# A change to a kernel

A Trainium2 kernel in raw Bass. Each change is traced through the code before it is run; then its result is given, and at the end why.

## The inputs

From the reference program:

~~~python
D_MODEL = 1024
BATCH = 1
SEQ = 256
DEPTH = 1
D_MIX = D_MODEL
ATT_HEADS = 8
HEAD_DIM = 64
D_ATT = ATT_HEADS * HEAD_DIM
CONV_GROUPS = 8
D_CONV = D_MIX - D_ATT
CONV_WIDTH = 31
Q_BLOCK = 128
N_EXPERTS = 32
TOP_K = 4
D_FF = 1024
SWIGLU_LIMIT = 7.0
SWIGLU_ALPHA = 1.702
RMS_EPS = 1e-6
LN_EPS = 1e-5
MASK_VALUE = -1e30
D_IN = 3 * D_ATT + ATT_HEADS + 2 * D_CONV
kernel_name = "hybrid_fox_conformer_moe_layer"
_drawn_inputs = setup_inputs
def setup_inputs(seed: int = 0) -> dict:
    key = jax.random.key(seed)
    ks = jax.random.split(key, 20)
    f32 = jnp.float32
    nrm = lambda k, shape, s: jax.random.normal(k, shape, f32) * s
    return {
        "x": nrm(ks[0], (BATCH, SEQ, D_MODEL), 1.0),
        "norm_mix_g": 1.0 + nrm(ks[1], (D_MODEL,), 0.02),
        "w_in": nrm(ks[2], (D_MODEL, D_IN), D_MODEL ** -0.5),
        "b_f": jax.random.uniform(ks[3], (ATT_HEADS,), f32, 1.0, 5.0),
        "b_glu": nrm(ks[4], (2 * D_CONV,), 0.02),
        "w_dw": nrm(ks[5], (CONV_WIDTH, D_CONV), CONV_WIDTH ** -0.5),
        "b_dw": nrm(ks[6], (D_CONV,), 0.02),
        "ln_g": 1.0 + nrm(ks[7], (D_CONV,), 0.02),
        "ln_b": nrm(ks[8], (D_CONV,), 0.02),
        "w_out": nrm(ks[9], (D_MIX, D_MODEL), D_MIX ** -0.5),
        "norm_ffn_g": 1.0 + nrm(ks[10], (D_MODEL,), 0.02),
        "w_router": nrm(ks[11], (D_MODEL, N_EXPERTS), D_MODEL ** -0.5),
        "b_router": nrm(ks[12], (N_EXPERTS,), 0.01),
        "w_gu": nrm(ks[13], (N_EXPERTS, D_MODEL, 2 * D_FF), D_MODEL ** -0.5),
        "b_gu": nrm(ks[14], (N_EXPERTS, 2 * D_FF), 0.02),
        "w_down": nrm(ks[15], (N_EXPERTS, D_FF, D_MODEL), D_FF ** -0.5),
        "b_down": nrm(ks[16], (N_EXPERTS, D_MODEL), 0.02),
        "norm_final_g": 1.0 + nrm(ks[17], (D_MODEL,), 0.02),
    }
def setup_inputs(seed=0):
    import zlib
    import numpy as np
    out = dict(_drawn_inputs(seed))
    spreads = {}
    factors = {'b_gu': 5.555, 'b_down': 6.379, 'norm_final_g': 2.869}
    for name, (base, spread) in spreads.items():
        noise = np.random.default_rng([zlib.crc32(name.encode()), seed]).standard_normal(out[name].shape)
        drawn = base * np.exp(spread * noise) if base else spread * noise
        out[name] = __import__('jax').numpy.asarray(drawn.astype(out[name].dtype))
    for name, factor in factors.items():
        out[name] = (out[name] * factor).astype(out[name].dtype)
    return out
~~~

## The kernel

This version passes the check below. Parts that the changes do not touch are left out, as marked.

~~~python
from contextlib import ExitStack
import concourse.bass as bass
import numpy as np
from concourse import mybir
F32 = mybir.dt.float32
BF16 = mybir.dt.bfloat16
I32 = mybir.dt.int32
U32 = mybir.dt.uint32
ALU = mybir.AluOpType
ACT = mybir.ActivationFunctionType
AX = mybir.AxisListType
P = 128
TOP_K = 4
# ... lines 14 to 19 left out
SENTINEL = 3e38
# ... lines 21 to 23 left out
BLOCK = 512
CAP = 64
def hybrid_layer(nc, x, norm_mix_g, w_in, b_f, b_glu, w_dw, b_dw, ln_g, ln_b, w_out, norm_ffn_g,
                 w_router, b_router, w_gu, b_gu, w_down, b_down, norm_final_g, out):
    _, SEQ, D = x.shape
    HEADS = b_f.shape[0]
# ... lines 30 to 33 left out
    E = w_router.shape[1]
    D_FF = w_down.shape[1]
    TB = SEQ // P
    KB = D // P
    CB = D_CONV // P
    FB = D_FF // P
    HALF = D // 2
# ... lines 41 to 48 left out
    PIECE_SLOT = {"glu_a": 2, "glu_g": 3, "q": 4, "k": 5, "v": 6, "out_conv": 9, "out_att": 10}
# ... lines 50 to 98 left out
    GROUPS = [(0, [0, 1, 2, 3]), (0, [4, 5, 6, 7])] + [(1, [h, h + 1]) for h in range(0, HEADS, 2)]
    with ExitStack() as ctx:
        def sb(name, shape, dt):
            return ctx.enter_context(nc.sbuf_tensor(name, shape, dt))
        def sem(name):
            return ctx.enter_context(nc.semaphore(name))
# ... lines 105 to 107 left out
        def blocks(first, n=1):
            return main[:, first * BLOCK:(first + n) * BLOCK]
# ... lines 110 to 113 left out
        hn = [blocks(6, 2), blocks(10, 2)]
        h_t = [blocks(at, 2).rearrange("p (k t) -> p k t", k=KB) for at in (8, 0)]
# ... lines 116 to 122 left out
        tok_t = blocks(0).rearrange("p (k c) -> p k c", k=KB)
# ... lines 124 to 137 left out
        wf_sb = unit(16)[:, 7 * SEQ:8 * SEQ].rearrange("p (k h) -> p k h", k=KB)
        count_i = unit(16)[:, 6 * SEQ:7 * SEQ].bitcast(I32)
        v_sb = blocks(0, 2).rearrange("p (s n) -> p s n", s=TB)
# ... lines 141 to 143 left out
        channel_sum = ln_s[:, 1, :]
        conv_y = blocks(10, 2).rearrange("p (c t) -> p c t", c=CB)
        att_y = blocks(12, 2).rearrange("p (c t) -> p c t", c=CB)
# ... lines 147 to 152 stand in the diff
        lent = sb("lent", [P, 2, BLOCK], F32)
        bgu_rows = sb("bgu_rows", [P, HALF], F32)
        bgu_wide = spare[:, :]
        assert 4 * E == P
        extra_sel = lent[:, 0, 0:4 * CAP].rearrange("p (u h c) -> p u h c", u=2, h=2)
        gates_t = extra_sel[0:E, :, :, :].rearrange("p u h c -> p (u h c)")
        ident = sb("ident", [P, P], F32)
        ident_b = lent[:, 1, 4 * CAP + P // 2:4 * CAP + P].bitcast(BF16)
        causal = lent[:, 1, 4 * CAP:4 * CAP + P // 2].bitcast(BF16)
        upto = sb("upto", [P, P], BF16)
        ones_b = sb("ones_b", [P, P], BF16)
        mean_w = unit(15)[:, 5 * SEQ - P:5 * SEQ]
        count = sb("count", [P, SEQ], F32)
# ... lines 166 to 172 stand in the diff
        stat = sb("stat", [P, 16], F32)
        amax = lent[:, 1, 456:480].rearrange("p (g n) -> p g n", n=4)
        asum = lent[:, 1, 480:504].rearrange("p (g n) -> p g n", n=4)
        assert len(GROUPS) == 6 and HEADS == 8 and TB * (E + 8 - TOP_K) == 72
        logits = sb("logits", [P, TB, E + 8 - TOP_K], F32)
        others = lent[:, 1, 384:384 + TB * (E + 8 - TOP_K)].rearrange("p (t e) -> p t e", t=TB)
# ... lines 179 to 189 stand in the diff
        weighted = lent[:, 1, 0:4 * CAP].rearrange("p (t c) -> p t c", t=TB)
        resid = ctx.enter_context(nc.psum_tensor("resid", [P, TB, D], F32))
        work = ctx.enter_context(nc.psum_tensor("work", [P, 4, 512], F32))
        GATE_BANK, UP_BANK, TURN_BANK, OUT_BANK = range(4)
        S_BANKS, T_BANK, O_BANK = (2, 3, 1, 2, 1, 2), 3, 0
        def act_bank(n):
            return TURN_BANK if isinstance(n, int) and n < E - 1 else GATE_BANK
        x_in = [sem(f"x_in{t}") for t in range(TB)]
        vecs_in, dw_in, wf_in, bf_in = sem("vecs_in"), sem("dw_in"), sem("wf_in"), sem("bf_in")
        bgu_in, router_in, final_gain_in = sem("bgu_in"), sem("router_in"), sem("final_gain_in")
        bdown_in, decay_in, result_out = sem("bdown_in"), sem("decay_in"), sem("result_out")
        glu_in = [{name: sem(f"{name}_in{half}") for name in PIECES[:2]} for half in range(2)]
        piece_in = {name: sem(f"{name}_in") for name in PIECES[2:]}
        load_full = [sem(f"load_full{s}") for s in range(LOAD_SEMS)]
        units_used, spare_in = sem("units_used"), sem("spare_in")
        up_spare_in, down_spare_in = sem("up_spare_in"), sem("down_spare_in")
        BDOWN_EXPERT = 4
        ident_step, ident_ready, consts_step, consts_ready = sem("ident_step"), sem("ident_ready"), sem("consts_step"), sem("consts_ready")
        count_step, count_ready, aug_zeroed = sem("count_step"), sem("count_ready"), sem("aug_zeroed")
        pads_ready = sem("pads_ready")
        x_squared, x_mean, x_root, x_scale, xn_ready = sem("x_squared"), sem("x_mean"), sem("x_root"), sem("x_scale"), sem("xn_ready")
        vecs_turned, cols_ready, xn_turned, xnt_ready, x_added = sem("vecs_turned"), sem("cols_ready"), sem("xn_turned"), sem("xnt_ready"), sem("x_added")
        xnt_acted, resid_opened = sem("xnt_acted"), sem("resid_opened")
        wf_zeroed, f_sum_ready, f_done, f_copied, taps_turned = sem("wf_zeroed"), sem("f_sum_ready"), sem("f_done"), sem("f_copied"), sem("taps_turned")
        proj_done, proj_copied, u_ready = sem("proj_done"), sem("proj_copied"), sem("u_ready")
        taps_started, tap_done, fg_step, decay_exp, decay_ready = sem("taps_started"), sem("tap_done"), sem("fg_step"), sem("decay_exp"), sem("decay_ready")
        mean_done, centred, squared, squares_summed, var_done, var_ready, root_ready = sem("mean_done"), sem("centred"), sem("squared"), sem("squares_summed"), sem("var_done"), sem("var_ready"), sem("root_ready")
        ln_step, normed, swish_sig, conv_ready = sem("ln_step"), sem("normed"), sem("swish_sig"), sem("conv_ready")
        scores_done, max_step, max_ready, exp_done, sum_step, probs_ready = sem("scores_done"), sem("max_step"), sem("max_ready"), sem("exp_done"), sem("sum_step"), sem("probs_ready")
        probs_turned, probs_t_ready, att_done, att_copied = sem("probs_turned"), sem("probs_t_ready"), sem("att_done"), sem("att_copied")
# ... lines 220 to 229 stand in the diff
        gate_clamped, up_clamped, sig_ready, glu_ready, act_ready = sem("gate_clamped"), sem("up_clamped"), sem("sig_ready"), sem("glu_ready"), sem("act_ready")
        act_turned, act_t_ready, y_ready, scattered = sem("act_turned"), sem("act_t_ready"), sem("y_ready"), sem("scattered")
        y_last, extra_sel_ready, bgu_ready = sem("y_last"), sem("extra_sel_ready"), sem("bgu_ready")
        o_squared, o_mean, o_root, o_scale, result_ready = sem("o_squared"), sem("o_mean"), sem("o_root"), sem("o_scale"), sem("result_ready")
        o_gained, last_ready = sem("o_gained"), sem("last_ready")
        last_half_ready = sem("last_half_ready")
        FIRST = 2
        OPS = TAPS - FIRST + 2
        BANK_OF = {n: (n - 1) % 4 for n in range(1, 10)} | {10: 1, 11: 0}
# ... lines 239 to 245 stand in the diff
            return ring[:, s * SLOT:(s + 1) * SLOT]
        def slot_of_piece(name):
            return chunk(PIECE_SLOT[name])
# ... lines 249 to 263 left out
        def _(sp):
            for t in range(TB):
                sp.dma_start(x_sb[:, t, :], x[0, t * P:(t + 1) * P, :]).then_inc(x_in[t], 16)
            at = 0
            for vec, n in ((norm_mix_g, KB), (b_glu, 2 * CB), (b_dw, CB), (ln_g, CB), (ln_b, CB)):
                sp.dma_start(vec_rows[at:at + n, :], vec.rearrange("(a p) -> a p", p=P)).then_inc(vecs_in, 16)
                at += n
            sp.dma_start(gain_rows, norm_ffn_g.rearrange("(m q) -> m q", q=4 * P)).then_inc(vecs_in, 16)
            sp.dma_start(dw_rows, w_dw).then_inc(dw_in, 16)
            for half in range(2):
                for name in PIECES[:2]:
                    c = PIECE_COLS[name] + 256 * half
                    src = w_in[:, c:c + 256].rearrange("(k p) n -> p k n", p=P)
                    sp.dma_start(piece(name)[:, :, 256 * half:256 * half + 256], src).then_inc(glu_in[half][name], 16)
            for name in PIECES[2:]:
                if name.startswith("out"):
                    first = D_ATT if name == "out_conv" else 0
                    src = w_out[first:first + HALF, :].rearrange("(k p) n -> p k n", p=P)
# ... lines 282 to 284 left out
                sp.dma_start(piece(name), src).then_inc(piece_in[name], 16)
                if name == "q":
                    for h in range(2):
                        sp.dma_start(bgu_wide[2 * E * h:2 * E * (h + 1), :], b_gu.rearrange("e (r n) -> (e r) n", n=D_FF)).then_inc(bgu_in, 16)
            released_slots = {ROWS_SLOT: ((vecs_turned, 1), (taps_turned, 1)),
                        PIECE_SLOT["glu_a"]: ((proj_done, 5),), PIECE_SLOT["glu_g"]: ((proj_done, 5),), PIECE_SLOT["q"]: ((proj_done, 7),),
# ... lines 291 to 297 stand in the diff
                return weight_rows(e, u, size)
            def weight_rows(e, u, size):
                if u < UP_UNITS:
# ... lines 301 to 304 left out
            def ring_rows(first, size, rows):
                return ring[:, unit_at(first) * UNIT:(unit_at(first) + size) * UNIT].rearrange("p (b n) -> p b n", b=rows)
            def load(k):
                for first, size in pieces(k):
                    from_ = rows_of(first, size)
                    sp.dma_start(ring_rows(first, size, from_.shape[1]), from_).then_inc(load_full[k % LOAD_SEMS], 16)
            def load_spare_row(b):
                sp.dma_start(spare_rows[b], rows_of(ROW_SPARE, 1)[:, b, :]).then_inc(spare_in, 16)
            def load_up_spare():
                sp.wait_ge(part_pool, 1)
                sp.wait_ge(logits_done, 1)
                for bank in range(2):
# ... lines 317 to 323 stand in the diff
            for k, (first, size) in enumerate(LOADS):
                if first >= UNITS * E:
# ... lines 326 to 328 left out
                if first >= LAP_END:
                    sp.wait_ge(units_used, used_for(first + size - 1))
                elif first in released:
                    for used in released[first]:
                        sp.wait_ge(*used)
                load(k)
                if first == FIRST_LAP[2 * CONV_SLOT]:
                    sp.wait_ge(bgu_ready, 2)
# ... lines 337 to 341 left out
            sp.wait_ge(units_used, used_for(GAIN_PLACE))
            sp.dma_start(final_gain, norm_final_g.partition_broadcast(P)).then_inc(final_gain_in, 16)
            def extra(e, r, o):
                sp.wait_ge(units_used, o * UNITS + UNITS * E)
                for k, (first, size) in enumerate(LOADS):
                    if first >= UNITS * E:
                        from_ = weight_rows(e, first - UNITS * E, size)
                        sp.dma_start(ring_rows(first, size, from_.shape[1]), from_).then_inc(load_full[k % LOAD_SEMS], 16)
            extras(sp, extra, experts_over(sp))
            for n in range(HALVES):
                t, half = n // 2, slice(n % 2 * HALF, (n % 2 + 1) * HALF)
# ... lines 353 to 359 left out
        def _(pool):
# ... lines 361 to 382 left out
            nc.gpsimd.memset(place[:, :, E:E + 1], 0.0).then_inc(count_ready, 1)
            nc.gpsimd.memset(logits[:, :, E:E + 8 - TOP_K], SENTINEL).then_inc(sentinels_ready, 1)
# ... lines 385 to 394 left out
            pool.wait_ge(aug_zeroed, 3)
            nc.gpsimd.memset(q_aug[96:P, :, :], 0.0).then_inc(aug_zeroed, 1)
# ... lines 397 to 402 stand in the diff
                pool.wait_ge(o_gained, h + 1)
                nc.gpsimd.tensor_scalar(result[:, 0, half], result[:, 0, half], stat[:, 10:11], None, ALU.mult).then_inc(result_ready, 1)
        @block.scalar
        def _(act):
            act.wait_ge(wf_zeroed, 1)
            act.dma_start(wf_sb[:, :, 0:HEADS], w_in[:, F_COL:F_COL + HEADS].rearrange("(k p) n -> p k n", p=P)).then_inc(wf_in, 16)
            act.dma_start(bf_col[:, :], b_f.rearrange("(a b) -> a b", b=1)).then_inc(bf_in, 16)
            def mean_square(src, junk, into, done):
                nc.scalar.activation(junk, src, ACT.Square, accum_out=into).then_inc(done, 1)
            act.wait_ge(ident_ready, 1)
            nc.scalar.activation(stat[:, 15:16], ident[:, 0:1], ACT.Sqrt)
            for t in range(TB):
# ... lines 415 to 417 left out
                nc.scalar.activation(stat[:, 4 + t:5 + t], stat[:, 2 + t:3 + t], ACT.Sqrt).then_inc(x_root, 1)
            act.wait_ge(vecs_turned, 1)
            nc.scalar.activation(cols[:, :], work[:, 3, 0:36], ACT.Copy).then_inc(cols_ready, 1)
# ... lines 421 to 427 left out
            for t in range(TB):
                nc.scalar.activation(resid[:, t, :], x_sb[:, t, :], ACT.Copy).then_inc(x_added, 1)
            act.dma_start(wr_sb[:, :, :].rearrange("p (m b) n -> p m (b n)", b=4), w_router.rearrange("(m p b) n -> p m (b n)", p=P, b=4)).then_inc(router_in, 16)
# ... lines 431 to 472 left out
            for h in range(2):
                rows = slice(2 * E * h, 2 * E * (h + 1))
# ... lines 475 to 491 left out
            def copy_output(qb):
                act.wait_ge(att_done, 2 if qb == 0 else len(GROUPS))
                nc.scalar.activation(att_y[:, :, qb * P:(qb + 1) * P], work[:, O_BANK, :].rearrange("p (k t) -> p k t", k=4),
                                     ACT.Copy).then_inc(att_copied, 1)
# ... lines 496 to 502 left out
            for c in range(CB):
                act.wait_ge(normed, c + 1)
                nc.scalar.activation(ln_tmp[:, c, :], conv_y[:, c, :], ACT.Sigmoid,
                                     bias=cols[:, LN_B + c:LN_B + c + 1]).then_inc(swish_sig, 1)
            copy_values(11)
            exps(2)
            exps(3)
            copy_output(0)
# ... lines 511 to 528 stand in the diff
            act.wait_ge(conv_ready, CB)
            mean_square(hn[0], squares_junk[0], stat[:, 8:9], h_squared)
# ... lines 531 to 544 stand in the diff
                act.wait_ge(gates_turned, 1)
                nc.scalar.activation(gates_t, work[0:E, TURN_BANK, 0:SEQ], ACT.Copy).then_inc(gates_t_ready, 1)
            def load_bdown():
# ... lines 548 to 552 left out
            def copy_act(n):
                act.wait_ge(act_turned, n + 1)
                to = last_act_flat if isinstance(n, int) and n == E - 1 else act_t_flat
                nc.scalar.activation(to, work[:, act_bank(n), :], ACT.Copy).then_inc(act_t_ready, 1)
            def copy_scatter(pair, buffer, rows, scattered_before):
# ... lines 558 to 560 left out
                nc.scalar.activation(scatter_sb[buffer][0:rows, :], work[0:rows, TURN_BANK, 0:TB * P], ACT.Copy).then_inc(scatter_ready, 1)
# ... lines 562 to 597 left out
            for t in range(TB):
                for h in range(2):
                    act.wait_ge(scattered, total * (HALVES * (SEQ // CAP - 1)) + (HALVES * (PAIRS - 1) + 2 * t + h + 1))
# ... lines 601 to 603 left out
                nc.scalar.activation(stat[:, 8 + t:9 + t], stat[:, 6 + t:7 + t], ACT.Sqrt).then_inc(o_root, 1)
# ... lines 605 to 610 left out
        def _(dve):
            V = nc.vector
            def inv_rms(n, src, mid, into, squared_sem, mean_sem, root_sem, scale_sem, roots_before=0):
                dve.wait_ge(squared_sem, n + 1)
                V.tensor_scalar(mid[0], src, 1.0 / D, RMS_EPS, ALU.mult, ALU.add).then_inc(mean_sem, 1)
# ... lines 616 to 618 left out
            def inv_rms_of_halves(n, squared_before, first, second, partial, mid, into, squared_sem, mean_sem, root_sem, scale_sem,
                                  roots_before=0):
                dve.wait_ge(squared_sem, squared_before + 1)
                V.tensor_scalar(partial, first, 1.0 / D, RMS_EPS, ALU.mult, ALU.add).then_inc(mean_sem, 1)
                dve.wait_ge(mean_sem, squared_before + 1)
                dve.wait_ge(squared_sem, squared_before + 2)
                V.tensor_scalar(mid[0], second, 1.0 / D, partial, ALU.mult, ALU.add).then_inc(mean_sem, 1)
                dve.wait_ge(root_sem, n + 1 + roots_before)
# ... lines 627 to 633 stand in the diff
                V.tensor_scalar(xn[:, t, :], x_sb[:, t, :], stat[:, 6 + t:7 + t], None, ALU.mult).then_inc(xn_ready, 1)
            dve.wait_ge(cols_ready, 1)
            for n in (0, 2, 3):
                t, g = n // 2, n % 2
                dve.wait_ge(xn_turned, n + 1)
                V.tensor_tensor(xn_t[:, 4 * g:4 * g + 4, t * P:(t + 1) * P], work[:, n, :].rearrange("p (k t) -> p k t", k=4),
                                cols[:, G_MIX + 4 * g:G_MIX + 4 * g + 4].unsqueeze(2).to_broadcast([P, 4, P]),
                                ALU.mult).then_inc(xnt_ready, 1)
            dve.wait_ge(proj_copied, 1)
            V.scalar_tensor_tensor(fg[:, 1, :], fg[:, 0, :], -1.0, fg[:, 0, :], ALU.mult, ALU.min).then_inc(fg_step, 1)
            dve.wait_ge(decay_exp, 1)
            V.tensor_scalar(fg[:, 3, :], fg[:, 2, :], 1.0, None, ALU.add).then_inc(fg_step, 1)
            dve.wait_ge(decay_exp, 2)
            V.scalar_tensor_tensor(fg[:, 5, :], fg[:, 0, :], 0.0, fg[:, 4, :], ALU.min, ALU.subtract).then_inc(fg_step, 1)
            V.memset(fg[:, 1, :], 1.0).then_inc(fg_step, 1)
            dve.wait_ge(fg_step, 4)
            V.tensor_tensor_scan(fg[:, 4, :], fg[:, 1, :], fg[:, 5, :], 0.0, ALU.mult, ALU.add).then_inc(fg_step, 1)
            dve.wait_ge(fg_step, 5)
            V.tensor_scalar(fg[:, 2, :], fg[:, 4, :], 1.0 / SCALE, None, ALU.mult).then_inc(decay_ready, 1)
            V.tensor_scalar(fg[:, 3, :], fg[:, 4, :], -1.0 / SCALE, None, ALU.mult).then_inc(decay_ready, 1)
# ... lines 654 to 709 left out
            V.tensor_tensor(channel_sum, ln_tmp[:, 0, :], ln_tmp[:, 1, :], ALU.add).then_inc(squares_summed, 1)
            normalise(1)
            dve.wait_ge(var_done, 1)
            V.tensor_scalar(ln_s[:, 0, :], work[:, LN_BANK, SEQ:2 * SEQ], LN_EPS, None, ALU.add).then_inc(var_ready, 1)
# ... lines 714 to 716 left out
            for c in range(CB):
                V.scalar_tensor_tensor(conv_y[:, c, :], conv_y[:, c, :], cols[:, LN_G + c:LN_G + c + 1], ln_s[:, 0, :],
                                       ALU.mult, ALU.mult).then_inc(normed, 1)
            copy_turned(0)
            for c in range(CB):
                dve.wait_ge(swish_sig, c + 1)
                V.scalar_tensor_tensor(conv_y[:, c, :], conv_y[:, c, :], cols[:, LN_B + c:LN_B + c + 1], ln_tmp[:, c, :],
                                       ALU.add, ALU.mult).then_inc(conv_ready, 1)
            row_max(2)
            copy_turned(1)
            for g in range(3, len(GROUPS) + 2):
                if g < len(GROUPS):
                    row_max(g)
                if g <= len(GROUPS):
# ... lines 731 to 733 left out
            steps = [0]
            def then(ins):
                steps[0] += 1
# ... lines 737 to 744 stand in the diff
            def less_first_part(t, cut, casts):
                dve.wait_ge(part_act, casts)
                V.scalar_tensor_tensor(hn[t][:, cut], hn[t][:, cut], stat[:, 14 + t:15 + t], hn_parts[t][0][:, cut],
                                       ALU.mult, ALU.subtract).then_inc(part_dve, 1)
            def third_part(t, cut, casts):
# ... lines 750 to 804 stand in the diff
                dve.wait_ge(gathered, g)
                for t in range(TB):
                    done = V.tensor_scalar(select[:, t, :], count[:, bass.ds(r * CAP, CAP)], place[:, t, bass.ds(e, 1)], None,
                                           ALU.is_equal)
                done.then_inc(select_ready, 1)
            def weigh_tokens(e, r, parity, turned_before):
                if turned_before is not None:
                    dve.wait_ge(weighted_turned, turned_before)
                for t in range(TB):
                    done = V.tensor_scalar(weighted[:, t, parity * CAP:(parity + 1) * CAP], count[:, bass.ds(r * CAP, CAP)],
                                           place[:, t, bass.ds(e, 1)], gates[:, t, bass.ds(e, 1)], ALU.is_equal, ALU.mult)
                done.then_inc(weighted_ready, 1)
            def expert_pass(n, used):
# ... lines 818 to 822 left out
                V.tensor_tensor(sig_h, sig_h, gate_h, ALU.mult).then_inc(glu_ready, 1)
                dve.wait_ge(glu_ready, n + 1)
# ... lines 825 to 840 stand in the diff
                .then_inc(gates_ready, 1)
            dve.wait_ge(gates_ready, 1)
            then(V.tensor_scalar(over_f[0], work[0:1, TURN_BANK, TB * E:TB * E + E], float(CAP), None, ALU.is_gt))
            then(V.memset(over_f[3], 1.0))
            then(V.tensor_tensor_scan(over_f[1], over_f[3], over_f[0], 0.0, ALU.mult, ALU.add))
            then(V.tensor_tensor(over_f[2], over_f[1], over_f[0], ALU.subtract))
            then(V.tensor_copy(over[:, 0, :], over_f[0]))
            then(V.tensor_copy(over[:, 1, :], over_f[2]))
            V.tensor_copy(over_all[:, :], over_f[1][:, E - 1:E]).then_inc(over_ready, 1)
# ... lines 850 to 875 left out
            def gained(t, h):
                half = slice(h * HALF, (h + 1) * HALF)
# ... lines 878 to 894 left out
        def _(pe):
            def mm(out_, lhsT, rhs, start, stop):
                return nc.tensor.matmul(out_, lhsT, rhs, start=start, stop=stop, skip_group_check=True)
# ... lines 898 to 1006 left out
            def project(name, t, h, blocks=range(4)):
                for kb in blocks:
                    last = mm(resid[:, t, h * HALF:(h + 1) * HALF],
                              (conv_y if name == "out_conv" else att_y)[:, kb, t * P:(t + 1) * P],
                              piece(name)[:, kb, h * HALF:(h + 1) * HALF], False, False)
                return last
# ... lines 1013 to 1045 left out
            def fill_in(count_):
                for _ in range(count_):
# ... lines 1048 to 1051 left out
                    if (name, t, h) == ("out_att", 0, 1):
                        last.then_inc(h_done, 1)
                    if (name, t, h) == ("out_conv", 1, 1):
                        last.then_inc(conv_added, 1)
# ... lines 1056 to 1069 left out
            weigh_values(5)
            def turn_h(t, g):
                if t == 0:
# ... lines 1073 to 1106 stand in the diff
                        row = 2 * E * h + 2 * e + bank
                        mm(work[CAP * h:CAP * (h + 1), bank, :], ident[:, row:row + 1].to_broadcast([P, CAP]), bgu_rows[:, :], True, False)
            pe.wait_ge(bgu_ready, 2)
            bias(0, (GATE_BANK,))
            pe.wait_ge(chosen_ready, 1)
            for t in range(TB):
                for s in range(t + 1):
                    mm(work[:, TURN_BANK, t * E:(t + 1) * E], (upto if s == t else ones_b)[:, :], chosen_b[:, s, :], s == 0, s == t)
# ... lines 1115 to 1149 left out
                    pe.wait_ge(load_full[k % LOAD_SEMS], landed(k) if o is None else o * 16 + landed(k))
            def extra_bias(e, o):
                pe.wait_ge(extra_sel_ready, o + 1)
# ... lines 1153 to 1160 stand in the diff
                        for h in range(2):
                            columns_ = up_spare[bank] if n == UP_SPARE else unit(unit_at(n))[:, bank * D_FF:(bank + 1) * D_FF]
                            w = columns_.rearrange("p (j h b) -> p h j b", h=2, b=4)[:, h, :, :]
                            to = work[CAP * h:CAP * (h + 1), bank, :].rearrange("p (j b) -> p j b", b=4)
                            last = mm(to, tok_t[:, kb, :], w, False, kb == KB - 1)
# ... lines 1166 to 1192 left out
            def expert(e):
# ... lines 1194 to 1207 left out
                    pe.wait_ge(scatter_ready, pair)
                    scatter(before, parity, 0)
                turn_act(e)
# ... lines 1211 to 1217 stand in the diff
                    turn_weights()
                if e == BDOWN_EXPERT - 1:
                    pe.wait_ge(scatter_ready, pair + 1)
                    turn_gates()
            def last_expert(e):
# ... lines 1223 to 1228 left out
                turn_weights()
                scatter(before, 1, 1)
                down(e - 1, e - 1, between=lambda: turn_act(e))
# ... lines 1232 to 1242 stand in the diff
                last.then_inc(gathered, 1)
            gather_first()
            for e in range(E - 1):
# ... lines 1246 to 1283 left out
~~~

## The check

Each version is built for the chip and then run in the instruction-level simulator with its race detector on. The run must end, and the outputs must be finite and agree with the reference within bounds. A version can fail by a data race, a semaphore race, a deadlock, NaN or inf, wrong values, a read of memory that it has not written, or a refusal by the build. The simulator fills memory that was never written with NaN and refuses most reads of bytes that still belong to an earlier tile.

## Change 1, to the kernel above

~~~diff
--- before.py
+++ after.py
@@ -147,6 +147,7 @@
         conv_odd = blocks(12, 2).rearrange("p (c t) -> p c t", c=CB)
         early_probs = blocks(12, 2).rearrange("p (b n) -> p b n", b=2)
         hn_parts = [[blocks(n).bitcast(BF16) for n in at] for at in ((14, 15, 2), (3, 4, 5))]
+        scaled_half = blocks(5)
         squares_junk = [blocks(14, 2), blocks(3, 2)]
         y_sb = [[blocks(9), blocks(10)], [blocks(12), blocks(13)]]
         final_gain = unit(unit_at(GAIN_PLACE))[:, 0:D]
@@ -166,7 +167,10 @@
         cols = sb("cols", [P, 36], F32)
         dw_cols = unit(16)[:, 6 * SEQ:6 * SEQ + CB * TAPS].rearrange("p (c j) -> p c j", c=CB)
         G_MIX, B_A, B_G, B_DW, LN_G, LN_B, G_FFN = 0, 8, 12, 16, 20, 24, 28
-        f_sum = lent[:, 1, 504:504 + HEADS]
+        tile_sum = lent[:, 0, 0:E]
+        f_sum = tile_sum[:, 0:HEADS]
+        route_parts = lent[:, 1, 0:TB * P].rearrange("p (t n) -> p t n", t=TB)
+        assert 4 * E == P
         bf_col = sb("bf_col", [HEADS, 1], F32)
         wr_sb = lent[:, 0, 4 * CAP:4 * CAP + KB * E].rearrange("p (k e) -> p k e", k=KB)
         br_row = sb("br_row", [P, E], F32)
@@ -179,11 +183,11 @@
         top8 = sb("top8", [P, TB, 8], F32)
         weights = sb("weights", [P, TB, E], F32)
         top_s = sb("top_s", [P, 2, TB], F32)
-        chosen = sb("chosen", [P, TB, E], F32)
+        over_rows = sb("over_rows", [1, TB, E], F32)
         chosen_b = sb("chosen_b", [P, TB, E], BF16)
         gates = sb("gates", [P, TB, E], F32)
         place = sb("place", [P, TB, E + 1], F32)
-        over_f = [kept[0:1, t, :] for kept in (weights, chosen) for t in range(TB)]
+        over_f = [kept[0:1, t, :] for kept in (weights, over_rows) for t in range(TB)]
         over = sb("over", [1, 2, E], I32)
         over_all = sb("over_all", [1, 1], I32)
         select = sb("select", [P, TB, CAP], BF16)
@@ -220,10 +224,10 @@
         conv_added, h_done, h_copied, h_squared, h_mean, h_root, h_scale = sem("conv_added"), sem("h_done"), sem("h_copied"), sem("h_squared"), sem("h_mean"), sem("h_root"), sem("h_scale")
         h1_copied, h_turned, ht_ready = sem("h1_copied"), sem("h_turned"), sem("ht_ready")
         part_act, part_dve, part_pool, part_last = sem("part_act"), sem("part_dve"), sem("part_pool"), sem("part_last")
-        logits_done = sem("logits_done")
+        logits_done, route_done, route_copied, part_rest = sem("logits_done"), sem("route_done"), [sem(f"route_copied{t}") for t in range(TB)], sem("part_rest")
         top_step, top_diff, top_exp, gates_ready = sem("top_step"), sem("top_diff"), sem("top_exp"), sem("gates_ready")
         sentinels_ready, choice_step = sem("sentinels_ready"), sem("choice_step")
-        choice_ready, chosen_ready = sem("choice_ready"), sem("chosen_ready")
+        chosen_ready = sem("chosen_ready")
         places_done, gates_turned, gates_t_ready, place_ready, over_ready = sem("places_done"), sem("gates_turned"), sem("gates_t_ready"), sem("place_ready"), sem("over_ready")
         select_ready, gathered, tok_t_ready = sem("select_ready"), sem("gathered"), sem("tok_t_ready")
         weighted_ready, weighted_turned, scatter_ready = sem("weighted_ready"), sem("weighted_turned"), sem("scatter_ready")
@@ -239,7 +243,9 @@
         LN_BANK = 2
         HALVES = 2 * TB
         HT_BANKS = ((1, 2), (0, 1))
-        LOGITS_BANKS = (3, 2)
+        LOGITS_BANKS, SUM_AT = (3, 2), 256
+        TOP_AT = 8 - TOP_K
+        H1_CUTS = [slice(0, 2 * P), slice(HALF, D), slice(2 * P, HALF)]
         def piece(name):
             return slot_of_piece(name).rearrange("p (k n) -> p k n", k=4 if name.startswith("out") else KB)
         def chunk(s):
@@ -291,7 +297,7 @@
                         PIECE_SLOT["k"]: ((proj_done, 9),), PIECE_SLOT["v"]: ((proj_done, 11),),
                         CONV_SLOT: ((proj_done, 11), (conv_ready, CB)),
                         KEYS_SLOT: ((tap_done, CB * OPS), (decay_in, 32), (scores_done, len(GROUPS))),
-                        PIECE_SLOT["out_conv"]: ((conv_added, 1),), PIECE_SLOT["out_att"]: ((h_done, 3),)}
+                        PIECE_SLOT["out_conv"]: ((conv_added, 1),), PIECE_SLOT["out_att"]: ((h_done, 4),)}
             released = {FIRST_LAP[2 * slot]: used for slot, used in released_slots.items()}
             def rows_of(first, size):
                 e, u = SEQUENCE[first]
@@ -317,7 +323,7 @@
                     sp.dma_start(up_spare[bank], rows_of(UP_SPARE, 1)[:, 0, bank * D_FF:(bank + 1) * D_FF]).then_inc(up_spare_in, 16)
             def load_down_spare():
                 row = rows_of(DOWN_SPARE, 1)
-                sp.wait_ge(choice_ready, 1)
+                sp.wait_ge(chosen_ready, 1)
                 sp.dma_start(lent[:, :, :].rearrange("p h n -> p (h n)"), row[:, 1, :]).then_inc(down_spare_in, 16)
                 sp.wait_ge(part_last, 2)
                 sp.dma_start(blocks(10, 2), row[:, 0, :]).then_inc(down_spare_in, 16)
@@ -397,6 +403,13 @@
             pool.wait_ge(aug_zeroed, 4)
             pool.wait_ge(part_act, 2)
             nc.gpsimd.tensor_tensor(hn_parts[0][2], hn[0], hn_parts[0][1], ALU.subtract).then_inc(part_pool, 1)
+            second = slice(HALF, D)
+            pool.wait_ge(h_scale, 2)
+            pool.wait_ge(probs_t_ready, len(GROUPS))
+            nc.gpsimd.tensor_scalar(scaled_half, hn[1][:, second], stat[:, 15:16], None, ALU.mult).then_inc(part_rest, 1)
+            pool.wait_ge(part_rest, 1)
+            pool.wait_ge(part_act, 4)
+            nc.gpsimd.tensor_tensor(hn[1][:, second], scaled_half, hn_parts[1][0][:, second], ALU.subtract).then_inc(part_rest, 1)
             pool.wait_ge(o_scale, 1)
             for h in range(2):
                 half = slice(h * HALF, (h + 1) * HALF)
@@ -511,18 +524,20 @@
             for g in range(4, len(GROUPS)):
                 exps(g)
             def root_h(t):
-                act.wait_ge(h_mean, 1 if t == 0 else 3)
+                act.wait_ge(h_mean, 1 if t == 0 else 4)
                 nc.scalar.activation(stat[:, 12 + t:13 + t], stat[:, 10 + t:11 + t], ACT.Sqrt).then_inc(h_root, 1)
-            def square_h1(half):
-                act.wait_ge(h1_copied, half + 1)
-                cut = slice(half * HALF, (half + 1) * HALF)
-                mean_square(hn[1][:, cut], squares_junk[1][:, cut], (stat[:, 9:10], stat[:, 0:1])[half],
-                            h_squared)
+            def square_h1(n):
+                act.wait_ge(h1_copied, n + 1)
+                cut = H1_CUTS[n]
+                mean_square(hn[1][:, cut], squares_junk[1][:, cut], (stat[:, 9:10], stat[:, 0:1], stat[:, 2:3])[n], h_squared)
+            def copy_route(t):
+                act.wait_ge(route_done, t + 1)
+                nc.scalar.activation(route_parts[:, t, :], work[:, LOGITS_BANKS[t], 0:P], ACT.Copy).then_inc(route_copied[t], 1)
             def cast_first_part(t, cut):
                 act.wait_ge(h_scale, t + 1)
                 nc.scalar.activation(hn_parts[t][0][:, cut], hn[t][:, cut], ACT.Copy, scale=stat[:, 14 + t:15 + t]).then_inc(part_act, 1)
-            def cast_second_part(t, cut, rests):
-                act.wait_ge(part_dve, rests)
+            def cast_second_part(t, cut, rest, rests):
+                act.wait_ge(rest, rests)
                 nc.scalar.activation(hn_parts[t][1][:, cut], hn[t][:, cut], ACT.Copy).then_inc(part_act, 1)
             whole, halves = slice(0, D), (slice(0, HALF), slice(HALF, D))
             act.wait_ge(h_copied, 1)
@@ -531,14 +546,15 @@
             copy_output(1)
             root_h(0)
             cast_first_part(0, whole)
-            cast_second_part(0, whole, 1)
-            square_h1(0)
-            square_h1(1)
+            cast_second_part(0, whole, part_dve, 1)
+            for n in range(3):
+                square_h1(n)
             root_h(1)
+            copy_route(0)
             cast_first_part(1, halves[0])
             cast_first_part(1, halves[1])
-            cast_second_part(1, halves[0], 2)
-            cast_second_part(1, halves[1], 3)
+            cast_second_part(1, halves[0], part_dve, 2)
+            cast_second_part(1, halves[1], part_rest, 2)
             act.wait_ge(top_diff, 1)
             nc.scalar.activation(weights[:, :, :], weights[:, :, :], ACT.Exp).then_inc(top_exp, 1)
             def copy_gates():
@@ -627,7 +643,7 @@
                 V.reciprocal(into, mid[1]).then_inc(scale_sem, 1)
                 dve.wait_ge(scale_sem, n + 1)
             dve.wait_ge(ident_ready, 1)
-            V.tensor_reduce(f_sum[:, :], ident[:, :].rearrange("p (i h) -> p h i", i=4)[:, 0:HEADS, :], AX.X, ALU.add).then_inc(f_sum_ready, 1)
+            V.tensor_reduce(tile_sum, ident[:, :].rearrange("p (i h) -> p h i", i=4), AX.X, ALU.add).then_inc(f_sum_ready, 1)
             for t in range(TB):
                 inv_rms(t, stat[:, t:t + 1], (stat[:, 2 + t:3 + t], stat[:, 4 + t:5 + t]), stat[:, 6 + t:7 + t],
                         x_squared, x_mean, x_root, x_scale)
@@ -737,8 +753,8 @@
                 ins.then_inc(top_step, 1)
                 dve.wait_ge(top_step, steps[0])
             dve.wait_ge(router_in, 32)
-            def copy_h_turned(t, g):
-                dve.wait_ge(h_turned, 2 * t + g + 1)
+            def copy_h_turned(t, g, turned):
+                dve.wait_ge(h_turned, turned)
                 V.tensor_tensor(h_t[t][:, 4 * g:4 * g + 4, :], work[:, HT_BANKS[t][g], :].rearrange("p (k t) -> p k t", k=4),
                                 cols[:, G_FFN + 4 * g:G_FFN + 4 * g + 4].unsqueeze(2).to_broadcast([P, 4, P]),
                                 ALU.mult).then_inc(ht_ready, 1)
@@ -750,55 +766,65 @@
                 dve.wait_ge(part_act, casts)
                 V.tensor_tensor(hn_parts[t][2][:, cut], hn[t][:, cut], hn_parts[t][1][:, cut], ALU.subtract).then_inc(part_last, 1)
             whole, halves = slice(0, D), (slice(0, HALF), slice(HALF, D))
+            def scale_logits(t):
+                dve.wait_ge(logits_done, t + 1)
+                V.scalar_tensor_tensor(logits[:, t, 0:E], work[:, LOGITS_BANKS[t], SUM_AT:SUM_AT + E], stat[:, 14 + t:15 + t], br_row[:, :],
+                                       ALU.mult, ALU.add).then_inc(choice_step, 1)
+            def find_largest(t, scaled):
+                dve.wait_ge(choice_step, scaled)
+                V.max(out=top8[:, t, :], in_=logits[:, t, :]).then_inc(choice_step, 1)
+            def strike_largest(t, found):
+                dve.wait_ge(choice_step, found)
+                V.match_replace(out=others[:, t, :], in_to_replace=top8[:, t, :], in_values=logits[:, t, :], imm_value=-SENTINEL)\
+                    .then_inc(choice_step, 1)
             def choose():
-                for t in range(TB):
-                    dve.wait_ge(logits_done, t + 1)
-                    V.scalar_tensor_tensor(logits[:, t, 0:E], work[:, LOGITS_BANKS[t], 0:E], stat[:, 14 + t:15 + t], br_row[:, :],
-                                           ALU.mult, ALU.add).then_inc(choice_step, 1)
-                for t in range(TB):
-                    dve.wait_ge(choice_step, t + 1)
-                    V.max(out=top8[:, t, :], in_=logits[:, t, 0:E]).then_inc(choice_step, 1)
-                dve.wait_ge(choice_step, 2 * TB)
-                V.memset(top8[:, :, TOP_K:8], SENTINEL).then_inc(choice_step, 1)
-                dve.wait_ge(choice_step, 2 * TB + 1)
                 dve.wait_ge(sentinels_ready, 1)
-                for t in range(TB):
-                    V.match_replace(out=others[:, t, :], in_to_replace=top8[:, t, :], in_values=logits[:, t, :], imm_value=-SENTINEL)\
-                        .then_inc(choice_step, 1)
-                dve.wait_ge(choice_step, 3 * TB + 1)
+                scale_logits(0)
+                find_largest(0, 1)
+                scale_logits(1)
+                strike_largest(0, 2)
+                find_largest(1, 3)
+                strike_largest(1, 5)
+                dve.wait_ge(choice_step, 6)
                 V.tensor_tensor(chosen_b[:, :, :], others[:, :, 0:E], logits[:, :, 0:E], ALU.not_equal).then_inc(chosen_ready, 1)
-                less_first_part(1, halves[1], 4)
-                V.tensor_tensor(chosen[:, :, :], others[:, :, 0:E], logits[:, :, 0:E], ALU.not_equal).then_inc(choice_ready, 1)
-                V.tensor_tensor(weights[:, :, :], logits[:, :, 0:E], top8[:, :, 0:1].to_broadcast([P, TB, E]), ALU.subtract)\
-                    .then_inc(top_diff, 1)
-                dve.wait_ge(choice_ready, 1)
+                less_first_part(1, halves[0], 3)
+                dve.wait_ge(chosen_ready, 1)
             def neighbours(view):
                 return view.rearrange("p (m j b) -> p m b j", j=P, b=4)
             def interleaved(view):
                 return view.rearrange("p (m b j) -> p m b j", j=P, b=4)
             dve.wait_ge(h_done, 1)
             V.tensor_copy(interleaved(hn[0]), neighbours(resid[:, 0, :])).then_inc(h_copied, 1)
-            copy_h_turned(0, 0)
-            copy_h_turned(0, 1)
+            copy_h_turned(0, 0, 1)
+            copy_h_turned(0, 1, 2)
             inv_rms(0, stat[:, 8:9], (stat[:, 10:11], stat[:, 12:13]), stat[:, 14:15], h_squared, h_mean, h_root, h_scale)
             less_first_part(0, whole, 1)
-            for half in (slice(0, HALF), slice(HALF, D)):
-                dve.wait_ge(h_done, 2 + half.start // HALF)
-                V.tensor_copy(interleaved(hn[1][:, half]), neighbours(resid[:, 1, half])).then_inc(h1_copied, 1)
-            copy_h_turned(1, 0)
+            def copy_quarter(q):
+                dve.wait_ge(h_done, 2 + 2 * q)
+                V.tensor_copy(hn[1][:, H1_CUTS[2 * q]].rearrange("p (b j) -> p b j", j=P),
+                              resid[:, 1, 0:HALF].rearrange("p (j b) -> p b j", b=4)[:, 2 * q:2 * q + 2, :]).then_inc(h1_copied, 1)
+            copy_quarter(0)
             dve.wait_ge(h_squared, 2)
             V.tensor_scalar(stat[:, 1:2], stat[:, 9:10], 1.0 / D, RMS_EPS, ALU.mult, ALU.add).then_inc(h_mean, 1)
+            dve.wait_ge(h_done, 3)
+            V.tensor_copy(interleaved(hn[1][:, halves[1]]), neighbours(resid[:, 1, halves[1]])).then_inc(h1_copied, 1)
             dve.wait_ge(h_mean, 2)
             dve.wait_ge(h_squared, 3)
-            V.tensor_scalar(stat[:, 11:12], stat[:, 0:1], 1.0 / D, stat[:, 1:2], ALU.mult, ALU.add).then_inc(h_mean, 1)
-            copy_h_turned(1, 1)
+            V.tensor_scalar(stat[:, 3:4], stat[:, 0:1], 1.0 / D, stat[:, 1:2], ALU.mult, ALU.add).then_inc(h_mean, 1)
+            copy_quarter(1)
+            copy_h_turned(1, 1, 3)
+            dve.wait_ge(h_mean, 3)
+            dve.wait_ge(h_squared, 4)
+            V.tensor_scalar(stat[:, 11:12], stat[:, 2:3], 1.0 / D, stat[:, 3:4], ALU.mult, ALU.add).then_inc(h_mean, 1)
+            copy_h_turned(1, 0, 4)
             dve.wait_ge(h_root, 2)
             V.reciprocal(stat[:, 15:16], stat[:, 13:14]).then_inc(h_scale, 1)
+            dve.wait_ge(route_done, 2)
+            V.tensor_copy(route_parts[:, 1, :], work[:, LOGITS_BANKS[1], 0:P]).then_inc(route_copied[1], 1)
             dve.wait_ge(h_scale, 2)
-            less_first_part(1, halves[0], 3)
             choose()
             dve.wait_ge(places_done, 1)
-            V.tensor_tensor(place[:, :, 0:E], work[:, TURN_BANK, 0:TB * E].rearrange("p (t e) -> p t e", t=TB), chosen[:, :, :],
+            V.tensor_tensor(place[:, :, 0:E], work[:, TURN_BANK, 0:TB * E].rearrange("p (t e) -> p t e", t=TB), chosen_b[:, :, :],
                             ALU.mult).then_inc(place_ready, 1)
             dve.wait_ge(place_ready, 1)
             def select_tokens(e, r, g):
@@ -825,16 +851,21 @@
                 dve.wait_ge(up_clamped, n + 1)
                 V.scalar_tensor_tensor(gate_h.rearrange("p (b j) -> p j b", b=4), up_h.rearrange("p (j b) -> p j b", b=4), 1.0,
                                        sig_h.rearrange("p (j b) -> p j b", b=4), ALU.add, ALU.mult).then_inc(act_ready, 1)
-            def copy_tokens(g):
+            def copy_tokens(g, rows=slice(0, KB)):
                 dve.wait_ge(gathered, g + 1)
-                V.tensor_tensor(tok_t, work[:, OUT_BANK, :].rearrange("p (k c) -> p k c", k=KB),
-                                cols[:, G_FFN:G_FFN + KB].unsqueeze(2).to_broadcast([P, KB, CAP]), ALU.mult).then_inc(tok_t_ready, 1)
+                V.tensor_tensor(tok_t[:, rows, :], work[:, OUT_BANK, :].rearrange("p (k c) -> p k c", k=KB)[:, rows, :],
+                                cols[:, G_FFN + rows.start:G_FFN + rows.stop].unsqueeze(2).to_broadcast([P, rows.stop - rows.start, CAP]),
+                                ALU.mult).then_inc(tok_t_ready, 1)
             select_tokens(0, 0, 0)
+            dve.wait_ge(part_rest, 2)
             third_part(1, halves[0], 5)
             third_part(1, halves[1], 6)
-            copy_tokens(0)
+            V.tensor_tensor(weights[:, :, :], logits[:, :, 0:E], top8[:, :, TOP_AT:TOP_AT + 1].to_broadcast([P, TB, E]), ALU.subtract)\
+                .then_inc(top_diff, 1)
+            copy_tokens(0, slice(0, KB // 2))
+            copy_tokens(0, slice(KB // 2, KB))
             dve.wait_ge(top_exp, 1)
-            then(V.tensor_tensor(weights[:, :, :], weights[:, :, :], chosen[:, :, :], ALU.mult))
+            then(V.tensor_tensor(weights[:, :, :], weights[:, :, :], chosen_b[:, :, :], ALU.mult))
             then(V.reduce_sum(top_s[:, 0, :], weights[:, :, :], AX.X))
             then(V.reciprocal(top_s[:, 1, :], top_s[:, 0, :]))
             V.tensor_tensor(gates[:, :, :], weights[:, :, :], top_s[:, 1, :].unsqueeze(2).to_broadcast([P, TB, E]), ALU.mult)\
@@ -1073,34 +1104,46 @@
                     pe.wait_ge(h_copied, 1)
                     pe.wait_ge(exp_done, len(GROUPS))
                 else:
-                    pe.wait_ge(h1_copied, g + 1)
-                    if g > 0:
-                        pe.wait_ge(ht_ready, 1)
+                    pe.wait_ge(h1_copied, 2)
+                    pe.wait_ge(ht_ready, 2)
                 for j in range(4):
+                    if (t, g, j) == (1, 0, 2):
+                        pe.wait_ge(h1_copied, 3)
                     last = nc.tensor.transpose(work[:, HT_BANKS[t][g], j * P:(j + 1) * P], hn[t][:, (4 * g + j) * P:(4 * g + j + 1) * P],
                                                ident[:, :])
                 last.then_inc(h_turned, 1)
             def route(t, blocks):
                 for kb in blocks:
-                    last = mm(work[:, LOGITS_BANKS[t], 0:E], h_t[t][:, kb, :], wr_sb[:, kb, :], kb == 0, kb == KB - 1)
+                    i = kb % 4
+                    last = mm(work[E * i:E * (i + 1), LOGITS_BANKS[t], 0:P], wr_sb[:, kb, :], h_t[t][:, kb, :], (kb < 4) == (t == 0), (kb < 4) == (t == 1))
                 return last
+            def add_routes(t):
+                pe.wait_ge(route_copied[t], 1)
+                mm(work[:, LOGITS_BANKS[t], SUM_AT:SUM_AT + E], route_parts[:, t, :], tile_sum, True, True).then_inc(logits_done, 1)
+            def project_quarter(q):
+                for kb in range(4):
+                    last = mm(resid[:, 1, 0:HALF].rearrange("p (j b) -> p j b", b=4)[:, :, 2 * q:2 * q + 2], att_y[:, kb, P:2 * P],
+                              piece("out_att")[:, kb, 0:HALF].rearrange("p (j b) -> p j b", b=4)[:, :, 2 * q:2 * q + 2], False, False)
+                last.then_inc(h_done, 1)
             turn_h(0, 0)
             turn_h(0, 1)
             fill_in(1)
             pe.wait_ge(att_copied, 2)
-            project("out_att", 1, 0).then_inc(h_done, 1)
+            project_quarter(0)
             project("out_att", 1, 1).then_inc(h_done, 1)
+            pe.wait_ge(h1_copied, 1)
+            project_quarter(1)
+            turn_h(1, 1)
             turn_h(1, 0)
             pe.wait_ge(router_in, 32)
-            pe.wait_ge(ht_ready, 2)
             pe.wait_ge(probs_t_ready, len(GROUPS))
-            route(0, range(0, KB // 2))
-            turn_h(1, 1)
-            route(0, range(KB // 2, KB)).then_inc(logits_done, 1)
+            route(0, range(0, KB)).then_inc(route_done, 1)
             pe.wait_ge(ht_ready, 3)
-            route(1, range(0, KB // 2))
+            route(1, range(KB // 2, KB))
             pe.wait_ge(ht_ready, 4)
-            route(1, range(KB // 2, KB)).then_inc(logits_done, 1)
+            route(1, range(0, KB // 2)).then_inc(route_done, 1)
+            add_routes(0)
+            add_routes(1)
             def bias(e, banks=(GATE_BANK, UP_BANK)):
                 for bank in banks:
                     for h in range(2):
@@ -1153,8 +1196,11 @@
                 for bank in (GATE_BANK, UP_BANK):
                     mm(work[:, bank, :], extra_sel[:, bank, :, :].rearrange("p h c -> p (h c)"), bgu_rows[:, :], True, False)
             def up(g, e, o=None):
-                pe.wait_ge(tok_t_ready, g + 1)
+                if not (isinstance(g, int) and g == 0):
+                    pe.wait_ge(tok_t_ready, g + 2)
                 for kb in range(KB):
+                    if isinstance(g, int) and g == 0 and kb % (KB // 2) == 0:
+                        pe.wait_ge(tok_t_ready, 1 + kb // (KB // 2))
                     n = PLACE[e, kb]
                     arrived_unit(n, o)
                     for bank in (GATE_BANK, UP_BANK):
@@ -1211,7 +1257,7 @@
                 if e > 1:
                     scatter(before, parity, 1)
                 if e < E - 2:
-                    pe.wait_ge(tok_t_ready, e + 2)
+                    pe.wait_ge(tok_t_ready, e + 3)
                     down(e, e)
                 if parity == 1:
                     pe.wait_ge(weighted_ready, e + 1)
@@ -1232,11 +1278,11 @@
                 down(e, e)
             def gather_first():
                 pe.wait_ge(select_ready, 1)
-                pe.wait_ge(part_pool, 1)
-                pe.wait_ge(part_act, 6)
                 for n in range(3 * TB):
-                    if n == 3 * TB - 1:
-                        pe.wait_ge(part_last, 2)
+                    if n == 2:
+                        pe.wait_ge(part_pool, 1)
+                    if n >= 3:
+                        pe.wait_ge(*((part_act, 4), (part_act, 6), (part_last, 2))[n - 3])
                     for kb in range(KB):
                         last = mm(work[:, OUT_BANK, kb * CAP:(kb + 1) * CAP], hn_parts[n // 3][n % 3][:, kb * P:(kb + 1) * P],
                                   select[:, n // 3, :], n == 0 and kb == 0, n == 3 * TB - 1)
~~~

### Trace

1. The diff in order.
- `scaled_half = blocks(5)`, the same bytes as `hn_parts[1][2]`.
- `tile_sum = lent[:, 0, 0:E]`; `f_sum` moves into it. `route_parts = lent[:, 1, 0:256]`.
- `chosen` goes; `over_rows` [1, TB, E] arrives; `over_f[2:4]` use it.
- Semaphores: `route_done`, `route_copied[2]`, `part_rest` added, `choice_ready` removed.
- `SUM_AT` 256, `TOP_AT` 4, `H1_CUTS`. The `out_att` release goes to `h_done` 4. `load_down_spare` waits on `chosen_ready`.
- Pool gains two ops. ScalarE: three squares, `copy_route(0)`, a changed second cast. VectorE: `choose`, quarter copies, split `copy_tokens`. TensorE: reordered `turn_h`, column-tiled `route`, `add_routes`, new waits in `up`, `down` and `gather_first`.

2. What does `tile_sum` hold? `ident` viewed `"p (i h) -> p h i", i=4` and reduced over i gives `tile_sum[p, h] = 1` iff p mod 32 = h. `f_sum` is its first 8 columns, the same values as before. Bytes: `lent[:,0,0:32]` lies below `wr_sb`, which starts at 256. `extra_sel` and `gates_t` overlap it; `gates_t` is written by ScalarE at `turn_gates`, at expert 3, after routing. The old `f_sum` in the other half was likewise live until its last use. Of the other `lent` views, `amax`/`asum` at 456 to 503, `others` at 384 to 455 and `causal` at 256 to 319 are all in half 1. No overlap.

3. `route_parts` is `lent[:,1,0:256]`, sharing with `weighted` at 0:256. `weighted` is first written by `weigh_tokens`, after gates. `causal` and `ident_b` start at 256. Whether an unprinted view lives in 0:256 cannot be seen.

4. Routing arithmetic. `mm(work[E*i:E*(i+1), bank, 0:P], wr_sb[:, kb, :], h_t[...])`: out [32, 128], lhsT [128, 32], rhs [128, 128]. Output starts at partition 0/32/64/96, a legal column tile. Each quadrant i gets kb = i and i+4. For t=0 the order is 0..7, start for kb<4, stop for kb≥4. For t=1 the order is 4..7 then 0..3; start is `(kb<4) == False`, true for kb≥4; stop for kb<4. `first_mm` clears bank × written quadrant, so the four groups stay apart. Then `add_routes`: lhsT `route_parts[:, t, :]` [128 parts, 128], rhs `tile_sum` [128, 32]; out[token, e] = sum over i of parts[32i+e, token]. Correct. Target columns 256:288 in the same bank, start True: bits are cleared but data at 0:128 stays, and it was already copied. `scale_logits` reads `SUM_AT`. Correct.

5. PSUM bank conflicts in routing. Banks (3, 2). t=0: ScalarE reads bank 3 after `route_done` 1, while TensorE writes route(1) in bank 2; `HT_BANKS` are 1,2 and 0,1. Is bank 2 free for route(1)? It held `HT_BANKS[0][1]`, read by VectorE in `copy_h_turned(0,1)`, `ht_ready` 2; TensorE waits `ht_ready` 3. Bank 3: it held T_BANK uses; TensorE waits `probs_t_ready` 6. VectorE reads bank 2 for route_parts 1 after `route_done` 2. `add_routes(0)` writes bank 3 after `route_copied[0]`; `add_routes(1)` writes bank 2 after `route_copied[1]`. Closed.

6. `h_t` and `turn_h(1, *)`. `turn_h(1,1)` first, into `HT_BANKS[1][1]` = 1, after `h1_copied` 2 and `ht_ready` 2 (bank 1 was t=0 g=0). It reads hn[1] columns 512 to 1023, written by the second `h1_copied`. `turn_h(1,0)` targets bank 0; j=0,1 read columns 0 to 255, quarter 0; at j=2 it waits `h1_copied` 3. Bank 0 was O_BANK; att_copied 2 is waited for earlier. VectorE: `copy_h_turned(1,1,3)` then `(1,0,4)`: `h_turned` 3 is (1,1), 4 is (1,0). route(1, 4..7) waits `ht_ready` 3, good.
`h_t[1]` is blocks(0,2), where `v_sb` lies, ordered by attention; TensorE waited `att_copied` 2.

7. `project_quarter`: out `[:, :, 2q:2q+2]` of "(j b)" with b=4: columns 4j+2q..+1, rhs same. Shape [128,128,2]; matches. Quarter copy: dest `H1_CUTS[2*q]`: q=0 gives slice(0,256), q=1 gives slice(256,512). Dest as "p (b j)" is [P,2,128]; source `"p (j b) -> p b j"` sliced `[:, 2q:2q+2, :]`. hn[b*128+j] = resid[4j+b], the interleaving. Correct. Race: quarter 0's copy reads resid t=1 first bank, and `project_quarter(1)` writes that bank; TensorE waits `h1_copied` 1. In between it projects half 1, another bank. `copy_quarter(0)` waits `h_done` 2, `copy_quarter(1)` 4, the half copy 3. `h_done` counts: 1 from out_att 0, 2, 3, 4. `released` 4 is right.
Does anything else read resid t=1 half 0 on ScalarE? None printed.

8. Sums of squares. `square_h1(0)` covers 0:256 into 9, (1) covers 512: into 0, (2) covers 256:512 into 2. Means: `stat 1`, then `3`, then `11`; `h_mean` 2, 3, 4. h_mean 1 is tile 0; root_h(1) waits 4. `stat` 2, 3 belonged to x's root chain, long done. Is there a semaphore count problem? `h_squared` reaches 4; VectorE waits 2,3,4. Order in VectorE: `dve.wait_ge(h_squared,2)` precedes the half copy; ScalarE's `square_h1(0)` needs only `h1_copied` 1 and `part_dve` 1, already issued. No cycle. Junk `blocks(3,2)` = blocks 3,4 = `hn_parts[1][0..1]`; same queue ScalarE cast follows the junk. ScalarE on ScalarE write-after-write is not awaited directly, but `h_scale` 2 depends on `h_squared` 4. Closed.

9. Pool: `scaled_half` = blocks 5, written after `h_scale` 2, `probs_t_ready` 6. It reads hn[1] second half; `stat[15]`. It then waits `part_rest` 1 and `part_act` 4. ScalarE casts: 1,2 for tile 0, 3 half 0, 4 half 1. The Pool write of hn[1][second] follows: readers of it are ScalarE cast 4 (waited), TensorE transposes of it (done, since `h_scale` 2 chains through VectorE's `copy_h_turned(1,1)`, h_turned 3), ScalarE squares (done). Block 5's earlier owner: likely a probs area, covered by the `h_scale` 2 and `probs_t_ready` 6 waits; the left-out lines are not visible. `hn_parts[1][2]` halves[1] is written by VectorE `third_part` after `part_rest` 2, which is past Pool's read of `scaled_half`. Block 5 as BF16 spans 1024 columns; same bytes, fine. `third_part(1, halves[0], 5)` also follows `part_rest` 2. Closed.

10. ScalarE `cast_second_part(1, halves[1], part_rest, 2)`: reads hn after Pool. `part_dve` 2 is `less_first_part(1, halves[0], 3)` inside `choose`. ScalarE waits `part_dve` 2 before the top_diff wait; VectorE reaches it after logits. `copy_route(0)` is before the casts; it needs `route_done` 1, needing `probs_t_ready`, `ht_ready` 2. No cycle. Pool's following `o_scale` wait is later work.

11. `choose`: `find_largest` runs V.max over `logits[:, t, :]`, 36 columns with four SENTINELs, so top8 = 4 sentinels + top 4. match_replace strikes both. `TOP_AT` 4 is the largest logit. Counters: scale0=1, max0=2, then scale1 (no wait), strike waits 2; is 2 possibly reached by scale1 without max0? Same VectorE queue is strict FIFO and completes in order; scale1=3, strike0=4, max1=5; `find_largest(1,3)`, `strike(1,5)`, final 6. In order counts match. `others` struck sentinels are at columns 32..35. chosen_b uses 0:E, exact 0/1.

12. `load_down_spare` overwrites all of `lent` after `chosen_ready`. Last readers of `lent`: `others` by the chosen_b op, which itself increments `chosen_ready`; `wr_sb`, `tile_sum`, `route_parts` by matmuls before logits_done. Previously `chosen` reread `others`; that is gone. The strike order is safe. But `weighted` and others come later, as before.

13. `top_diff` now after third parts, with ScalarE waiting behind casts 5,6; no cycle. `weights` were read previously nowhere else. `over_rows` has one partition and separate memory, written first by `then(V.memset(over_f[3]))`; `over_f[2]` after. Mixed dtype `chosen_b` as a second operand is legal.

14. `tok_t_ready` counts: copy_tokens(0) now gives 2, each later 1, so g+2; `down` e+3 is tokens e+1, was e+2: consistent. `up` for g=0 waits 1 at kb=0, 2 at kb=4. For a non-int g (extras), g+2 applies. `gathered` is waited twice at 1, harmless. Unprinted waits on `tok_t_ready` (last_expert) may exist and would be lower by one; not visible.

15. `gather_first`: n=0,1 need hn_parts[0][0], [0][1]; the removed waits leave these covered by VectorE's chain (`select_ready` follows `less_first_part(1)` waiting `part_act` 3, so casts 1 and 2 ended). n=2 waits part_pool. n=3 waits part_act 4, n=4 6, n=5 part_last 2. OUT_BANK 3 holds logits of t=0, read by VectorE before select. Closed.

16. Weighed: the riskiest access is Pool's in-place rewrite of hn[1]'s second half through block 5, closed by `part_act` 4 and `part_rest` 2. The remaining risk sits in left-out lines that use `lent` or `tok_t_ready`. The forecast is a pass.

Verdict before the run: it passes the check (chance of passing: 77 in 100).

### Result

The version passed the check. It also gave the right result on a Trainium2 chip.

## Why change 1 passed

A near version failed with a data race:

~~~text
PsumBankConflict: PSUM bank conflict (core 0): DVE READ(resid) and the earlier PE WRITE(resid) both use PSUM bank 3, partitions 0-31, and nothing orders them: the earlier instruction is PE instruction #322 and engine DVE is only synchronized with PE instructions through #318.
Prior Instruction I-2595 :  PE Matmult out=[dt.float32@resid_set+1538:[[2048, 128], [4, 128], [1, 2]]] in=[dt.float32@ring_set+44546:[[45056, 128], [4, 128], [1, 2]], dt.float32@main_set+7040:[[8192, 128], [1, 128]]] start_tensor_calc=False stop_tensor_calc=False tile_size=(128, 128) tile_position=(0, 0)  update:S[h_done]++1
[cut]
~~~

From that version to this one (the hunks that bear on the fault; 4 others are left out):

~~~diff
--- before.py
+++ after.py
@@ -246,5 +246,5 @@
         LOGITS_BANKS, SUM_AT = (3, 2), 256
         TOP_AT = 8 - TOP_K
-        H1_CUTS = [slice(0, HALF), slice(HALF, HALF + 2 * P), slice(HALF + 2 * P, D)]
+        H1_CUTS = [slice(0, 2 * P), slice(HALF, D), slice(2 * P, HALF)]
         def piece(name):
             return slot_of_piece(name).rearrange("p (k n) -> p k n", k=4 if name.startswith("out") else KB)
@@ -796,30 +796,30 @@
             dve.wait_ge(h_done, 1)
             V.tensor_copy(interleaved(hn[0]), neighbours(resid[:, 0, :])).then_inc(h_copied, 1)
-            copy_h_turned(0, 0)
-            copy_h_turned(0, 1)
+            copy_h_turned(0, 0, 1)
+            copy_h_turned(0, 1, 2)
             inv_rms(0, stat[:, 8:9], (stat[:, 10:11], stat[:, 12:13]), stat[:, 14:15], h_squared, h_mean, h_root, h_scale)
             less_first_part(0, whole, 1)
-            dve.wait_ge(h_done, 2)
-            V.tensor_copy(interleaved(hn[1][:, halves[0]]), neighbours(resid[:, 1, halves[0]])).then_inc(h1_copied, 1)
             def copy_quarter(q):
-                dve.wait_ge(h_done, 3 + q)
-                V.tensor_copy(hn[1][:, H1_CUTS[1 + q]].rearrange("p (b j) -> p b j", j=P),
-                              resid[:, 1, HALF:D].rearrange("p (j b) -> p b j", b=4)[:, 2 * q:2 * q + 2, :]).then_inc(h1_copied, 1)
+                dve.wait_ge(h_done, 2 + 2 * q)
+                V.tensor_copy(hn[1][:, H1_CUTS[2 * q]].rearrange("p (b j) -> p b j", j=P),
+                              resid[:, 1, 0:HALF].rearrange("p (j b) -> p b j", b=4)[:, 2 * q:2 * q + 2, :]).then_inc(h1_copied, 1)
             copy_quarter(0)
             dve.wait_ge(h_squared, 2)
             V.tensor_scalar(stat[:, 1:2], stat[:, 9:10], 1.0 / D, RMS_EPS, ALU.mult, ALU.add).then_inc(h_mean, 1)
+            dve.wait_ge(h_done, 3)
+            V.tensor_copy(interleaved(hn[1][:, halves[1]]), neighbours(resid[:, 1, halves[1]])).then_inc(h1_copied, 1)
             dve.wait_ge(h_mean, 2)
             dve.wait_ge(h_squared, 3)
             V.tensor_scalar(stat[:, 3:4], stat[:, 0:1], 1.0 / D, stat[:, 1:2], ALU.mult, ALU.add).then_inc(h_mean, 1)
             copy_quarter(1)
-            copy_h_turned(1, 0)
+            copy_h_turned(1, 1, 3)
             dve.wait_ge(h_mean, 3)
             dve.wait_ge(h_squared, 4)
             V.tensor_scalar(stat[:, 11:12], stat[:, 2:3], 1.0 / D, stat[:, 3:4], ALU.mult, ALU.add).then_inc(h_mean, 1)
-            copy_h_turned(1, 1)
+            copy_h_turned(1, 0, 4)
             dve.wait_ge(h_root, 2)
             V.reciprocal(stat[:, 15:16], stat[:, 13:14]).then_inc(h_scale, 1)
             dve.wait_ge(route_done, 2)
-            V.tensor_copy(route_parts[:, 1, :], work[:, LOGITS_BANKS[1], 0:P]).then_inc(route_copied, 1)
+            V.tensor_copy(route_parts[:, 1, :], work[:, LOGITS_BANKS[1], 0:P]).then_inc(route_copied[1], 1)
             dve.wait_ge(h_scale, 2)
             choose()
@@ -1116,13 +1116,13 @@
                 for kb in blocks:
                     i = kb % 4
-                    last = mm(work[E * i:E * (i + 1), LOGITS_BANKS[t], 0:P], wr_sb[:, kb, :], h_t[t][:, kb, :], kb < 4, kb >= 4)
+                    last = mm(work[E * i:E * (i + 1), LOGITS_BANKS[t], 0:P], wr_sb[:, kb, :], h_t[t][:, kb, :], (kb < 4) == (t == 0), (kb < 4) == (t == 1))
                 return last
             def add_routes(t):
-                pe.wait_ge(route_copied, t + 1)
+                pe.wait_ge(route_copied[t], 1)
                 mm(work[:, LOGITS_BANKS[t], SUM_AT:SUM_AT + E], route_parts[:, t, :], tile_sum, True, True).then_inc(logits_done, 1)
             def project_quarter(q):
                 for kb in range(4):
-                    last = mm(resid[:, 1, HALF:D].rearrange("p (j b) -> p j b", b=4)[:, :, 2 * q:2 * q + 2], att_y[:, kb, P:2 * P],
-                              piece("out_att")[:, kb, HALF:D].rearrange("p (j b) -> p j b", b=4)[:, :, 2 * q:2 * q + 2], False, False)
+                    last = mm(resid[:, 1, 0:HALF].rearrange("p (j b) -> p j b", b=4)[:, :, 2 * q:2 * q + 2], att_y[:, kb, P:2 * P],
+                              piece("out_att")[:, kb, 0:HALF].rearrange("p (j b) -> p j b", b=4)[:, :, 2 * q:2 * q + 2], False, False)
                 last.then_inc(h_done, 1)
             turn_h(0, 0)
@@ -1130,16 +1130,17 @@
             fill_in(1)
             pe.wait_ge(att_copied, 2)
-            project("out_att", 1, 0).then_inc(h_done, 1)
             project_quarter(0)
+            project("out_att", 1, 1).then_inc(h_done, 1)
+            pe.wait_ge(h1_copied, 1)
             project_quarter(1)
+            turn_h(1, 1)
             turn_h(1, 0)
-            turn_h(1, 1)
             pe.wait_ge(router_in, 32)
             pe.wait_ge(probs_t_ready, len(GROUPS))
             route(0, range(0, KB)).then_inc(route_done, 1)
             pe.wait_ge(ht_ready, 3)
-            route(1, range(0, KB // 2))
+            route(1, range(KB // 2, KB))
             pe.wait_ge(ht_ready, 4)
-            route(1, range(KB // 2, KB)).then_inc(route_done, 1)
+            route(1, range(0, KB // 2)).then_inc(route_done, 1)
             add_routes(0)
             add_routes(1)
~~~

The delicate place is the split projection of `resid[:, 1, 0:HALF]`. `project_quarter(0)` and `project_quarter(1)` write interleaved columns of one 2 KiB bank, while `copy_quarter(0)` reads that bank on VectorE. Disjoint columns do not help: the Trainium skill's PSUM page guards by bank and 32-partition quadrant, reads and writes alike.

Here `pe.wait_ge(h1_copied, 1)` stands before `project_quarter(1)`, and `copy_quarter(0)` gives that increment. Between the quarters TensorE writes `project("out_att", 1, 1)`, which lies in the other bank. The half copy waits `h_done` 3 and `copy_quarter(1)` waits `h_done` 4, so each reads a bank that TensorE has finished projecting into.

The near version split the second half, `HALF:D`, and ran `project_quarter(0)` and `project_quarter(1)` with no wait between. Its message names a PE write at `resid_set+1538`. That is 1024 + 512 + 2: tile 1, second half, quarter 1, hence bank 3. The write is PE instruction #322 and carries the `h_done` increment, so it is the last of quarter 1's four matmuls; #318, the last one that DVE is synchronized with, is the last of quarter 0. The DVE read is therefore `copy_quarter(0)`, which waited only `h_done` 3, the increment of quarter 0, and so left quarter 1's write unordered. The passing version moves the split to the first half and adds the wait. The rule comes from the skill page, and the message confirms it.

The trace in hindsight. The forecast was right. Step 7 decided it: it named the quarter 0 copy against `project_quarter(1)` and the `h1_copied` 1 wait. Step 16 instead ranked Pool's rewrite of `hn[1]` riskiest; the near run points to step 7's place.

Step 11 is false in "then scale1 (no wait)": `scale_logits(1)` waits `logits_done` 2. It only lacks a `choice_step` wait, and the counts 1 to 6 hold. Step 3 is wrong that `ident_b` starts at 256: `causal` does, and `ident_b` starts at 320. Both still lie above `route_parts`, so its conclusion stands.

Steps 3 and 14 left unseen lines open, and step 9 guessed at block 5's earlier owner. The pass settles these for the simulator; the chip gave the right result too.

To carry over. When a PSUM projection is split so that another engine copies one part early, check that the next matmul into the same bank waits for that copy, even where the columns are disjoint.
